# A change to a kernel

A Trainium2 kernel in Tile. Each change is traced through the code before it is run; then its result is given, and at the end why.

## The inputs

From the reference program:

~~~python
D_MODEL = 1024
BATCH = 1
SEQ = 512
DEPTH = 2
CTX_LEN = 256
GRID_W = 64
EPS = 1e-6
F_GROUPS = 4
F_GROUP_DIM = D_MODEL // 16
F_WIDTH = F_GROUPS * F_GROUP_DIM
M_HEADS = 4
M_HEAD_DIM = D_MODEL // 16
M_WIDTH = M_HEADS * M_HEAD_DIM
M_CONV_W = 3
M_CHUNK = 128
M_GATES = 2 * 2 * M_HEADS
A_HEADS = 8
A_NOPE = D_MODEL // 16
A_ROPE = D_MODEL // 32
A_V = D_MODEL // 16
A_WIDTH = A_HEADS * A_V
Q_LORA = 3 * D_MODEL // 8
KV_LORA = D_MODEL // 4
ROPE_BASE = 10000.0
Q_BLOCK = 128
D_MIX = F_WIDTH + M_WIDTH + A_WIDTH
IN_SIZES = (F_WIDTH, 2 * M_WIDTH, M_WIDTH, M_WIDTH, M_GATES, Q_LORA, KV_LORA, A_ROPE)
IN_COLS = sum(IN_SIZES)
N_EXPERTS = 16
EC_FACTOR = 2
EXPERT_FF = D_MODEL
kernel_name = "hybrid_fnet_mlstm_mla_ec_diffusion"
_drawn_inputs = setup_inputs
def setup_inputs(seed: int = 0) -> dict:
    key = jax.random.key(seed)
    ks = jax.random.split(key, 24)
    nrm = lambda k, shape, s: jax.random.normal(k, shape, jnp.float32) * s
    L, D = DEPTH, D_MODEL
    return {
        "x": nrm(ks[0], (BATCH, SEQ, D), 1.0),
        "c": nrm(ks[1], (BATCH, D), 1.0),
        "ctx": nrm(ks[2], (BATCH, CTX_LEN, D), 1.0),
        "c_ctx": nrm(ks[3], (D,), 1.0),
        "ada_w": nrm(ks[4], (L, D, 6 * D), 0.5 * D ** -0.5),
        "ada_b": nrm(ks[5], (L, 6 * D), 0.01),
        "norm1_g": 1.0 + nrm(ks[6], (L, D), 0.05),
        "norm2_g": 1.0 + nrm(ks[7], (L, D), 0.05),
        "w_in": nrm(ks[8], (L, D, IN_COLS), D ** -0.5),
        "m_conv_w": nrm(ks[9], (L, M_CONV_W, 2 * M_WIDTH), M_CONV_W ** -0.5),
        "m_conv_b": nrm(ks[10], (L, 2 * M_WIDTH), 0.01),
        "m_ib": nrm(ks[11], (L, 2, M_HEADS), 0.1),
        "m_fb": 3.0 + nrm(ks[12], (L, 2, M_HEADS), 0.5),
        "m_norm_g": 1.0 + nrm(ks[13], (L, M_WIDTH), 0.05),
        "a_qnorm_g": 1.0 + nrm(ks[14], (L, Q_LORA), 0.05),
        "a_wq_up": nrm(ks[15], (L, Q_LORA, A_HEADS * (A_NOPE + A_ROPE)), Q_LORA ** -0.5),
        "a_kvnorm_g": 1.0 + nrm(ks[16], (L, KV_LORA), 0.05),
        "a_wkv_up": nrm(ks[17], (L, KV_LORA, A_HEADS * (A_NOPE + A_V)), KV_LORA ** -0.5),
        "w_out": nrm(ks[18], (L, D_MIX, D), D_MIX ** -0.5),
        "router_w": nrm(ks[19], (L, D, N_EXPERTS), D ** -0.5),
        "e_w_gate": nrm(ks[20], (L, N_EXPERTS, D, EXPERT_FF), D ** -0.5),
        "e_w_up": nrm(ks[21], (L, N_EXPERTS, D, EXPERT_FF), D ** -0.5),
        "e_w_down": nrm(ks[22], (L, N_EXPERTS, EXPERT_FF, D), EXPERT_FF ** -0.5),
        "final_g": 1.0 + nrm(ks[23], (D,), 0.05),
    }
def setup_inputs(seed=0):
    import zlib
    import numpy as np
    out = dict(_drawn_inputs(seed))
    spreads = {}
    factors = {'ctx': 3.354,
     'ada_b': 5.25,
     'norm1_g': 4.107,
     'norm2_g': 3.535,
     'm_conv_b': 8.0,
     'm_ib': 8.0,
     'm_norm_g': 7.721,
     'a_qnorm_g': 8.0,
     'a_kvnorm_g': 8.0}
    for name, (base, spread) in spreads.items():
        noise = np.random.default_rng([zlib.crc32(name.encode()), seed]).standard_normal(out[name].shape)
        drawn = base * np.exp(spread * noise) if base else spread * noise
        out[name] = __import__('jax').numpy.asarray(drawn.astype(out[name].dtype))
    for name, factor in factors.items():
        out[name] = (out[name] * factor).astype(out[name].dtype)
    return out
~~~

## The kernel

This version passes the check below. Parts that the changes do not touch are left out, as marked.

~~~python
import math
from contextlib import ExitStack
import numpy as np
import concourse.bass as bass
import concourse.tile as tile
from concourse import mybir
F = mybir.dt.float32
R = mybir.dt.float32r
U32 = mybir.dt.uint32
AF = mybir.ActivationFunctionType
OP = mybir.AluOpType
AX = mybir.AxisListType
L = 2
D = 1024
TX = 512
TC = 256
T = TX + TC
NT = T // 128
KD = D // 128
NE = 16
CAPX = 64
CAPC = 32
CAP = CAPX + CAPC
SEGS = ((0, TX), (TX, TC))
EPS = 1e-6
BIG = 1e30
ACTS = "natural_log_exp_and_others"
V_ADAB, V_N1, V_N2, V_CW, V_CB, V_QN, V_KVN, V_MN = 0, 48, 56, 64, 76, 80, 83, 85
V_IB, V_FB, V_LAYER = 87, 88, 89
V_FG = L * V_LAYER
V_C = V_FG + 8
NV = V_C + 16
MT_MISC, MT_QK, MT_CKV, MT_CQ, MT_O = 0, 1, 5, 7, 10
NMT = 12
def _layout(a):
# ... lines 36 to 68 left out
    o["wout"] = wo.transpose(0, 3, 2, 4, 1, 5).reshape(L, 4, 128, 2048)
    wr = g["router_w"].reshape(L, KD, 128, NE).transpose(2, 0, 1, 3)
    o["wr"] = wr.reshape(128, L * KD * NE)
    o["eg"], o["eu"], o["ed"] = g["e_w_gate"], g["e_w_up"], g["e_w_down"]
    v = np.zeros((128, NV), np.float32)
    for l in range(L):
# ... lines 75 to 89 left out
    o["vec"] = v
    return {k: np.ascontiguousarray(a) for k, a in o.items()}
def _constants():
    o = {}
# ... lines 94 to 96 left out
    m = np.zeros((2, 128, 128), f32)
    m[0][s[:, None] > s[None, :]] = BIG
    m[1][s[:, None] < s[None, :]] = BIG
    o["masks"] = m.transpose(1, 0, 2).reshape(128, 256)
    cm = np.ones((40, T), f32)
    cm[:, ::128] = 0.0
    o["cmask"] = cm
    sel = np.zeros((128, 8), f32)
    for i in range(4):
        for j in range(2):
            sel[32 * i + j, j] = 1.0
    s16 = np.zeros((128, 16), f32)
    for i in range(4):
# ... lines 110 to 121 left out
    hst[64:] = np.eye(64)
    o["sel"] = np.concatenate([sel, s16, sp.reshape(128, 512), kst, hst], 1)
    rows = np.repeat(np.arange(8, dtype=f32), 64)
    colid = np.tile(np.arange(64, dtype=f32), 8)
    inv = (f32(10000.0) ** (-np.arange(8, dtype=f32) / f32(8))).astype(f32)
    ang = np.concatenate([rows[:, None] * inv, colid[:, None] * inv], -1).astype(f32)
    cs, sn = np.cos(ang).astype(f32).T, np.sin(ang).astype(f32).T
    c32 = np.concatenate([cs, cs], 0)
# ... lines 130 to 133 left out
    o["rope"] = np.concatenate([np.concatenate([one, c32, s32], 0), np.concatenate([c32, s32, one], 0)], 1)
    t = 2 * np.pi * (np.arange(512)[:, None] * np.arange(257)[None, :] % 512) / 512
    tab = np.concatenate([np.cos(t), np.sin(t)[:, 1:256]], 1) / 16.0
    o["dft"] = tab.reshape(4, 128, 512).transpose(1, 0, 2).reshape(128, 2048).astype(f32)
    j = np.arange(64)[:, None] * np.arange(64)[None, :] % 64
    c64, s64 = np.cos(2 * np.pi * j / 64), np.sin(2 * np.pi * j / 64)
    ch = np.zeros((128, 2, 3, 128))
# ... lines 141 to 145 left out
            ch[q, k, 2, q] = s64 * f
    o["ch"] = ch.reshape(128, 768).astype(f32)
    o["iota"] = np.broadcast_to(np.arange(512, dtype=f32), (128, 512))
    return {k: np.ascontiguousarray(a) for k, a in o.items()}
def weave(a, b):
    done = [False, False]
    while not all(done):
        for i, g in enumerate((a, b)):
            if not done[i]:
                try:
                    next(g)
                except StopIteration:
                    done[i] = True
VEARLY = 1
XB = 4
class _Filler:
    def __init__(self, f, layer, j):
        self.f, self.layer, self.j = f, layer, j
    def __call__(self):
        self.f(self.layer, self.j)
class _Kernel:
    def __init__(self, es, tc, io, out, dbg=None):
        self.es, self.tc, self.nc, self.io, self.out = es, tc, tc.nc, io, out
        self.dbg = dbg or {}
        self.nscr = 0
        nc = self.nc
        sb = self.sb = self.pool("sb", 1)
        self.ps = es.enter_context(tc.tile_pool(name="ps", bufs=2, space=bass.MemoryType.PSUM))
        self.dram = es.enter_context(tc.tile_pool(name="dram", bufs=1, space=bass.MemoryType.DRAM))
        nc.scalar.preload_act_table_set(ACTS)
        self.ring = self.pool("ring", 1)
        self.XT = {}
        self.vec = sb.tile([128, NV], F, name="vec")
        nc.sync.dma_start(self.vec, io["vec"])
        self.ident = sb.tile([128, 128], F, name="ident")
        nc.sync.dma_start(self.ident, io["ident"])
        self.sel = sb.tile([128, 728], F, name="sel")
        nc.sync.dma_start(self.sel, io["sel"])
        self.iota = sb.tile([128, 512], F, name="iota")
        self.ones = sb.tile([128, 128], F, name="ones")
        nc.vector.memset(self.ones, 1.0)
        nc.sync.dma_start(self.iota, io["iota"])
        self.mod = [[sb.tile([128, 2, 2], F, name=f"mod{l}_{j}") for j in range(24)] for l in range(L)]
        self.cs = sb.tile([128, KD, 32], F, name="cs")
        self.fillers = []
        self.sq = {}
    def pool(self, name, bufs, **kw):
        return self.es.enter_context(self.tc.tile_pool(name=name, bufs=bufs, **kw))
    def big(self):
        return self.ps.tile([128, 1024], F, name="big", tag="big", bufs=3)
    def small(self):
        return self.ps.tile([128, 512], F, name="sm", tag="sm", bufs=2)
    def dump(self, name, ap):
        if name in self.dbg:
            self.nc.sync.dma_start(self.dbg[name], ap)
    def mm(self, out, a, b, start, stop):
        self.nc.tensor.matmul(out, a, b, start=start, stop=stop)
    def tr(self, out, in_):
        p = in_.shape[0]
        self.nc.tensor.transpose(out, in_, self.ident[:p, :p])
    def low(self, out, x, h, eng=None):
        (eng or self.nc.vector).tensor_tensor(out=out, in0=x, in1=h.bitcast(F), op=OP.subtract)
    def copy(self, out, x):
        self.nc.scalar.activation(out, x, AF.Copy)
    def vslice(self, l, off, n=1):
        b = l * V_LAYER + off
        return self.vec[:, b:b + n]
    def newton(self, r, v, t):
        nc = self.nc
        nc.vector.scalar_tensor_tensor(t, r, -0.5, r, op0=OP.mult, op1=OP.mult)
        nc.vector.tensor_tensor(out=t, in0=t, in1=v, op=OP.mult)
        nc.vector.scalar_tensor_tensor(r, t, 1.5, r, op0=OP.add, op1=OP.mult)
    def rstd(self, r, v, t):
        nc = self.nc
        nc.scalar.activation(t, v, AF.Ln)
        nc.scalar.activation(r, t, AF.Exp, scale=-0.5)
        self.newton(r, v, t)
    def log_sigmoid(self, out, x):
        nc = self.nc
        nc.scalar.activation(out, x, AF.Abs)
        nc.scalar.activation(out, out, AF.Exp, scale=-1.0)
        nc.scalar.activation(out, out, AF.Ln, bias=1.0)
        nc.vector.scalar_tensor_tensor(out, x, 0.0, out, op0=OP.min, op1=OP.subtract)
    def place(self, i, dt=F):
        return self.sb.tile([128, XB, T], dt, name=f"X{i}", tag=f"X{i}", bufs=1)
    def load_x(self, i, src, w=slice(0, T)):
        x = self.place(i)
        for k in range(XB):
            self.XT[i * XB + k] = x[:, k]
            self.nc.sync.dma_start(x[:, k, w], src[i * XB + k, :, w])
    def scratch(self):
        self.nscr += 1
        return self.ring.tile([128, 1024], R, name="scr", tag=("wH", "wL")[self.nscr % 2], bufs=2)[:, 0:T].bitcast(F)
    def slot(self, dt=F, name="s3"):
        return self.s3.tile([128, T], dt, name=name, tag="s3", bufs=self.nslot)
    def square(self, m, x, w, scratch, eng=None):
        nc = self.nc
        eng = eng or nc.gpsimd
        sq = scratch()
        nc.scalar.activation(sq[:, w], x[:, w], AF.Square)
        s = self.sq.get(w.start, []) if m else []
        if len(s) > 1:
            eng.tensor_tensor(out=s[0][:, w], in0=s[0][:, w], in1=s[1][:, w], op=OP.add)
        self.sq[w.start] = s[0:1] + [sq]
    def rstd_cols(self, nt, dim):
        nc = self.nc
        ps = self.small()
        ends = sorted(self.sq) + [128 * nt]
        for a, b in zip(ends, ends[1:]):
            x, y = self.sq.pop(a)
            nc.vector.tensor_tensor(out=x[:, a:b], in0=x[:, a:b], in1=y[:, a:b], op=OP.add)
            for t in range(a // 128, b // 128):
                self.mm(ps[:, 2 * t:2 * t + 2], x[:, t * 128:(t + 1) * 128], self.ones[:, 0:2], True, True)
        c = self.sb.tile([128, 3, NT], F, name="rc", tag="rc", bufs=2)
        v, u, r = (c[:, i, 0:nt] for i in range(3))
        nc.vector.tensor_scalar(v, ps[:, 0:2 * nt:2], 1.0 / dim, EPS, op0=OP.mult, op1=OP.add)
        self.rstd(r, v, u)
        return r
    def spread(self, r, nt):
        ps = self.big()
        for t in range(nt):
            d = self.sb.tile([128, 128], F, name="dg", tag="dg", bufs=3)
            self.nc.vector.tensor_scalar(d, self.ident, r[:, t:t + 1], None, op0=OP.mult)
            self.mm(ps[:, t * 128:(t + 1) * 128], self.ones, d, True, True)
        return ps
    def halves(self, x, w, name="hl"):
        h, lo = self.slot(R, name + "H"), self.slot(R, name + "L")
        self.copy(h[:, w], x[:, w])
        self.low(lo[:, w], x[:, w], h[:, w])
        return h, lo
    def piece(self, src, n=2048, pool=None):
        raw = (pool or self.ring).tile([128, 2048], F, name="raw", tag="raw", bufs=4 if pool else 2)
        self.nc.sync.dma_start(raw[:, :n], src)
        return raw
    def split(self, raw, eng=None, pool=None):
        n = raw.shape[1]
        h, lo = ((pool or self.ring).tile([128, 1024], R, name=t, tag=t, bufs=2) for t in ("wH", "wL"))
        self.copy(h[:, :n], raw)
        self.low(lo[:, :n], raw, h[:, :n], eng)
        return h[:, :n], lo[:, :n]
    def fill(self, n=1):
        for _ in range(n):
            if self.fillers:
                self.fillers.pop(0)()
    def mm3(self, ps, w, h, segs, ks):
        (wh, wl), (hh, hl) = w, h
        for i, k in enumerate(ks):
            f, e = i == 0, i == len(ks) - 1
            for a, n in segs:
                self.mm(ps[:, a:a + n], wh(k), hh(k, a, n), f, False)
                self.mm(ps[:, a:a + n], wh(k), hl(k, a, n), False, False)
            for a, n in segs:
                self.mm(ps[:, a:a + n], wl(k), hh(k, a, n), False, e)
    def conditioning(self):
        nc = self.nc
        c = self.vec[:, V_C:V_C + 16].rearrange("p (k s) -> p k s", s=2)
        nc.vector.memset(self.cs.rearrange("p a b -> p (a b)"), 0.0)
        cs = self.cs[:, :, 0:2]
        nc.scalar.activation(cs, c, AF.Exp, scale=-1.0)
        nc.vector.tensor_scalar(cs, cs, 1.0, None, op0=OP.add)
        nc.vector.reciprocal(cs, cs)
        nc.vector.tensor_tensor(out=cs, in0=cs, in1=c, op=OP.mult)
    def ada(self, l, j, pool=None):
        nc = self.nc
        raw = self.piece(self.io["ada"][l, j], pool=pool)
        ps = self.small()
        for i in range(2):
            for g in range(4):
                k = 2 * g + i
                self.mm(ps[32 * g:32 * g + 32, 0:256], self.cs[:, k, :], raw[:, k * 256:(k + 1) * 256], i == 0, i == 1)
        row = self.sb.tile([128, 256], F, name="arow", tag="arow", bufs=2)
        self.copy(row, ps[:, 0:256])
# ... lines 318 to 324 left out
    def md(self, l, b, s):
        return self.mod[l][b // 2][:, b % 2, s:s + 1]
    def gain(self, l, which, p):
        nc = self.nc
        x = self.mod[l][4 + 12 * which + p]
        g = self.vslice(l, (V_N2 if which else V_N1) + 2 * p, 2)
        nc.vector.tensor_scalar(x, x, 1.0, None, op0=OP.add)
        nc.vector.tensor_tensor(out=x, in0=x, in1=g.unsqueeze(2).to_broadcast([128, 2, 2]), op=OP.mult)
    def attention(self, l):
        nc, io, tc = self.nc, self.io, self.tc
        ctxout = l < L - 1
        segs = SEGS if ctxout else SEGS[:1]
        hi = T if ctxout else TX
        nt = NT if ctxout else 4
        w = slice(0, hi)
        full = slice(0, T)
        with ExitStack() as es:
            P = lambda name, bufs=1, **kw: es.enter_context(tc.tile_pool(name=f"{name}{l}", bufs=bufs, **kw))
# ... lines 343 to 350 left out
            else:
                home = self.dram.tile([KD, 128, T], F, name=f"home{l}")
# ... lines 353 to 359 left out
            if l == 0:
                win[0] = self.piece(io["win"][l, 0])
                with tc.tile_pool(name="ada0", bufs=1, side="right") as ap:
# ... lines 363 to 367 left out
            mp = esr.enter_context(tc.tile_pool(name=f"mp{l}", bufs=1, side="right"))
            masks = mp.tile([128, 2, 128], F, name="masks")
# ... lines 370 to 386 left out
            def group(mt, sg):
                if mt // 2 not in win:
                    win.clear()
                    win[mt // 2] = self.piece(io["win"][l, mt // 2])
                wh, wl = self.split(win[mt // 2][:, 1024 * (mt % 2):1024 * (mt % 2) + 1024], nc.gpsimd)
                self.fill()
                ps = self.big()
                self.mm3(ps, (lambda k: wh[:, k * 128:(k + 1) * 128], lambda k: wl[:, k * 128:(k + 1) * 128]), hh, sg, list(range(KD)))
                return ps
# ... lines 396 to 433 left out
            va = mp.tile([128, NT, 4, 65], F, name="va")
# ... lines 435 to 437 left out
                def ckv(m):
                    ps = group(MT_CKV + m, SEGS)
                    ckvT.append(self.slot(name="ckvT"))
                    self.copy(ckvT[m], ps[:, 0:T])
                def cq(m):
                    ps = group(MT_CQ + m, segs)
                    cqT.append(self.slot(name="cqT"))
                    self.copy(cqT[m][:, w], ps[:, w])
                def gate(m):
                    ps = group(MT_O + m, segs)
                    self.log_sigmoid(so[m][:, w], ps[:, w])
                    nc.scalar.activation(so[m][:, w], so[m][:, w], AF.Exp)
# ... lines 450 to 461 left out
                def putf(t, ps):
                    self.copy(fH[t // 3][:, t % 3], ps)
                    self.low(fL[t // 3][:, t % 3], ps, fH[t // 3][:, t % 3])
# ... lines 465 to 474 left out
            def chain():
                yield from self.mlstm_rows(l, mp, gi, gf)
                yield from self.mlstm(l, mp, qk, va, masks, nt)
# ... lines 478 to 482 left out
            P = lambda name: self.em.enter_context(tc.tile_pool(name=f"{name}{l}", bufs=1, side="right"))
# ... lines 484 to 487 left out
            def done(m):
                self.square(m, self.XT[m], w, self.slot)
                self.route_block(l, m, segs)
# ... lines 491 to 506 left out
    def mlstm_rows(self, l, mp, gi, gf):
# ... lines 508 to 519 left out
        M = rw("M")
        m = mp.tile([40, 8], F, name="m")
# ... lines 522 to 527 left out
        G = [self.slot(name=f"G{d}") for d in range(2)]
        for d in range(2):
            nc.gpsimd.memset(G[d], 0.0)
        Mt = rw("Mt")
        def put(dst, q, src, scale=None):
            o = dst[0][q:q + 8, :]
            q2 = q if dst[1] is not dst[0] else 32
            for x, y in ((o[:, TX:T], src[0:8, 0:TC]), (o[:, 0:TX], src[0:8, TC:T]), (dst[1][q2:q2 + 8, 0:T][:, ::-1], src[32:40, :])):
                if scale is None:
                    nc.vector.tensor_copy(x, y)
                else:
                    nc.scalar.activation(x, y, AF.Exp, scale=scale)
        yield
        put([Mt, Mt], 0, M)
        Md = self.dram.tile([8, T], F, name=f"Md{l}")
# ... lines 543 to 545 left out
        last = ch(M)[:, :, 127:128].to_broadcast([40, NT, 128])
# ... lines 547 to 558 left out
        ar = mp.tile([40, 8], F, name="ar")
        nc.vector.tensor_tensor(out=ar[:, 0:NT], in0=m[:, 0:NT], in1=ch(M)[:, :, 127], op=OP.subtract)
        nc.scalar.activation(ar[:, 0:NT], ar[:, 0:NT], AF.Exp)
        ps = self.small()
        for i in range(4):
            self.mm(ps[:, i * 8:i * 8 + NT], self.sel[0:40, 24 + 128 * i:24 + 128 * (i + 1)], ar[:, 0:NT], True, True)
        ast = mp.tile([128, 4, 8], F, name="ast")
        nc.vector.tensor_copy(ast[:, :, 0:NT], ps[:, 0:32].rearrange("p (a b) -> p a b", b=8)[:, :, 0:NT])
        GT = mp.tile([128, NT, 2, 4, 4], F, name="GT")
# ... lines 568 to 575 left out
    def mlstm(self, l, mp, qk, va, masks, nt):
# ... lines 577 to 580 left out
        C = mp.tile([128, 2, NT, 2, 130], F, name="C")
        nc.gpsimd.memset(C.rearrange("p a b c d -> p (a b c d)"), 0.0)
        for j in range(NT - 1):
            for d in range(2):
                t = order[d][j]
                kw = mp.tile([128, 4, 64], F, name="kw", tag="kw", bufs=3)
# ... lines 587 to 602 left out
        for t in range(nt):
            sl = slice(t * 128, (t + 1) * 128)
            S = self.big()
# ... lines 606 to 609 left out
            for d in range(2):
                j = order[d].index(t)
                mb = mp.tile([128, 4, 128], F, name="mb", tag="mb", bufs=2)
# ... lines 613 to 616 left out
                E = mp.tile([128, 512], F, name="E", tag="E", bufs=2)
# ... lines 618 to 627 left out
                nm = mp.tile([128, 4, 65], F, name="nm", tag="nm", bufs=2)
                nc.vector.tensor_tensor(out=nm, in0=v4(ps[:, 512:772]), in1=col(t, d, 1).unsqueeze(2).to_broadcast([128, 4, 65]), op=OP.mult)
                nc.vector.tensor_tensor(out=nm, in0=nm, in1=v4(ps[:, 0:260]), op=OP.add)
                dn = mp.tile([128, 4], F, name="dn", tag="dn", bufs=2)
# ... lines 632 to 642 left out
    def mlstm_end(self, l, mp, so, y, nt, w):
        nc, hs = self.nc, self.hs
        ss = mp.tile([128, 3, NT * 4], F, name="ss")
        for t in range(nt):
            sq = mp.tile([128, 4, 64], F, name="sq", tag="kw", bufs=3)
# ... lines 648 to 662 left out
        nc, io = self.nc, self.io
        raw = self.piece(io["ch"], T)
# ... lines 665 to 707 left out
    def latents(self, l, src, off, w, dim):
        for k, x in enumerate(src):
            self.square(k, x, w, self.slot, self.nc.vector)
        r = self.spread(self.rstd_cols(w.stop // 128, dim), w.stop // 128)
        yield
        out = []
        for i, x in enumerate(src):
            self.nc.vector.scalar_tensor_tensor(x[:, w], x[:, w], self.vslice(l, off + i), r[:, w], op0=OP.mult, op1=OP.mult)
            out.append(self.halves(x, w, "n"))
        yield
        return out
    def rotary_keys(self, krr):
        nc = self.nc
        rk = self.slot(name="rk")
        nc.sync.dma_start(rk[64:128, :], self.io["rope"][64:128, 0:T])
        nc.vector.tensor_tensor(out=krr[64:128, :], in0=krr[64:128, :], in1=rk[64:128, :], op=OP.mult)
        ps = self.big()
        for a, n in SEGS:
            self.mm(ps[:, a:a + n], self.sel[64:128, 536:664], krr[64:128, a:a + n], True, True)
        return self.halves(ps, slice(0, T), "kr")
    def values(self, l, nkv):
        wh, wl = self.split(self.piece(self.io["wkv"][l][:, 0:1024], 1024)[:, 0:1024])
# ... lines 730 to 744 left out
    def mla(self, l, y, segs, w, nt, home):
        nc, io, tc = self.nc, self.io, self.tc
        scale = 96.0 ** -0.5
        nq, nkv, kr = self.lat
        with tc.tile_pool(name=f"ma{l}", bufs=1, side="right") as wp:
            rope = wp.tile([128, 2, T], F, name="rope")
# ... lines 751 to 782 left out
            def keys(blk):
                return (0, SEGS) if blk < 2 else (TX, SEGS[1:])
            def scores(hd, blk, i):
# ... lines 786 to 793 left out
                st = wp.tile([128, 4], F, name="st", tag="st", bufs=8)
# ... lines 795 to 801 left out
            def turn(hd, blk, i, pr):
                k0, _ = keys(blk)
                kn = (T - k0) // 128
                if i == 0:
                    pts[hd, blk] = [wp.tile([128, 6, 256], R, name="pt", tag="pt", bufs=4) for _ in range(2)]
                pt = pts[hd, blk]
                ps = self.big()
                for k in range(kn):
                    self.tr(ps[:, k * 128:(k + 1) * 128], pr[:, k0 + k * 128:k0 + (k + 1) * 128])
                pv = ps[:, 0:kn * 128].rearrange("p (a b) -> p a b", b=128)
                o = slice(i * 128, (i + 1) * 128)
                self.copy(pt[0][:, 0:kn, o], pv)
                self.low(pt[1][:, 0:kn, o], pv, pt[0][:, 0:kn, o])
            def values(hd, blk):
# ... lines 816 to 820 left out
                for k in range(kn):
                    v = vHL[hd // XB][:, hd % XB, k0 // 128 + k, :]
                    self.mm(ps, v, pt[0][:, k, :], k == 0, False)
                    self.mm(ps, v, pt[1][:, k, :], False, k == kn - 1)
                hv = wp.tile([64, 256], F, name="hv", tag="hv", bufs=2)
                self.copy(hv, ps[64:128, :])
                nc.vector.tensor_tensor(out=yr[p][64 * h:64 * h + 64, blk * 256:blk * 256 + 256], in0=ps[0:64, :], in1=hv, op=OP.add)
            units = [(hd, blk, i) for hd in range(8) for blk in range(nt // 2) for i in range(2)]
            LAG = 5
            probs = {}
            prep(0)
            for n in range(len(units) + LAG + 1):
                if n < len(units):
                    u = units[n]
                    probs[n] = scores(*u)
                    if u[1:] == (0, 1) and u[0] < 7:
                        prep(u[0] + 1)
                m = n - LAG
                if 0 <= m < len(units):
                    turn(*units[m], probs.pop(m))
                m = n - LAG - 1
                if 0 <= m < len(units) and units[m][2] == 1:
                    values(*units[m][:2])
                    if units[m][1] == nt // 2 - 1:
# ... lines 845 to 849 left out
            for k, x in enumerate(y[0:4] + [yr[p] for p in range(4)]):
                y[k] = self.halves(x, w, "y")
    def route_begin(self, l, segs):
        nc, mo = self.nc, self.mo
        wr = self.slot(name="wr")[:, 0:KD * NE].rearrange("p (k e) -> p k e", k=KD)
        nc.sync.dma_start(wr.rearrange("p k e -> p (k e)"), self.io["wr"][:, l * KD * NE:(l + 1) * KD * NE])
        ws = self.slot(name="ws")[:, 0:256].rearrange("p (k s e) -> p k s e", k=KD, s=2)
        wg = self.slot(name="wg")[:, 0:512].rearrange("p (k s e) -> p k s e", k=KD, s=2)
        nc.gpsimd.memset(wg, 0.0)
        for p in range(KD // 2):
            for s in range(len(segs)):
                q = slice(2 * p, 2 * p + 2)
                for o, j in ((ws[:, q, s, :], 12), (wg[:, q, s, 0:NE], 16)):
                    nc.vector.tensor_tensor(out=o, in0=wr[:, q, :], in1=self.mod[l][j + p][:, :, s:s + 1].to_broadcast([128, 2, NE]), op=OP.mult)
        self.wg, self.lsh = wg, []
        for s in range(len(segs)):
            ps = self.small()
            for k in range(KD):
                self.mm(ps[:, 0:NE], self.ones, ws[:, k, s, :], k == 0, k == KD - 1)
            self.lsh.append(mo.tile([128, NE], F, name=f"lsh{s}"))
            self.copy(self.lsh[s], ps[:, 0:NE])
        self.hsh = []
        for s in range(len(segs)):
            for i in range(2):
                ps = self.small()
                for k in range(4):
                    d = self.sb.tile([128, 128], F, name="dg", tag="dg", bufs=3)
                    nc.gpsimd.tensor_scalar(d, self.ident, self.md(l, 24 + 4 * i + k, s), 1.0, op0=OP.mult, op1=OP.mult)
                    self.mm(ps[:, k * 128:(k + 1) * 128], self.ones, d, True, True)
                self.hsh.append(self.slot(name="hsh")[:, 0:512])
                self.copy(self.hsh[-1], ps)
    def route_block(self, l, m, segs):
        x = self.slot(name="xg")
        for s, (a, n) in enumerate(segs):
            self.nc.scalar.activation(x[:, a:a + n], self.XT[m][:, a:a + n], AF.Copy, scale=self.md(l, 32 + m, s))
        self.xg.append(x)
        if m % 4 == 3:
            if m == 3:
                self.lps = self.big()
            for g in range(4):
                k = m - 3 + g
                for s, (a, n) in enumerate(segs):
                    self.mm(self.lps[32 * g:32 * g + 32, a:a + n], self.wg[:, k, s, :], self.XT[k][:, a:a + n], m == 3, m == KD - 1)
    def route_end(self, l, segs):
        nc, mo = self.nc, self.mo
        ctxout = len(segs) > 1
        nt = (segs[-1][0] + segs[-1][1]) // 128
        w = slice(0, 128 * nt)
        lg = self.slot(name="lg")
        self.copy(lg[:, w], self.lps[:, w])
        r = self.rstd_cols(nt, D)
        ps = self.small()
        for t in range(nt):
            self.mm(ps[:, t * NE:(t + 1) * NE], lg[:, t * 128:(t + 1) * 128], self.sel[:, 8:24], True, True)
        lv = ps[:, 0:nt * NE].rearrange("p (t e) -> p t e", e=NE)
        sm = mo.tile([128, 3, NT], F, name="sm")
        af = mo.tile([128, NT, NE], F, name="af")
        bc = lambda x: x.unsqueeze(2).to_broadcast([128, nt, NE])
        nc.vector.tensor_tensor(out=af[:, 0:nt], in0=lv, in1=bc(r), op=OP.mult)
        for s, (a, n) in enumerate(segs):
            t = slice(a // 128, (a + n) // 128)
            nc.vector.tensor_tensor(out=af[:, t], in0=af[:, t], in1=self.lsh[s].unsqueeze(1).to_broadcast([128, n // 128, NE]), op=OP.add)
        nc.vector.tensor_reduce(out=sm[:, 0, 0:nt], in_=af[:, 0:nt], axis=AX.X, op=OP.max)
        nc.vector.tensor_tensor(out=af[:, 0:nt], in0=af[:, 0:nt], in1=bc(sm[:, 0, 0:nt]), op=OP.subtract)
        nc.scalar.activation(af[:, 0:nt], af[:, 0:nt], AF.Exp)
        nc.vector.tensor_reduce(out=sm[:, 1, 0:nt], in_=af[:, 0:nt], axis=AX.X, op=OP.add)
        nc.vector.reciprocal(sm[:, 2, 0:nt], sm[:, 1, 0:nt])
        afp = mo.tile([128, 2, 96], F, name="afp")
        nc.gpsimd.memset(afp, -1.0)
        for u in range(2):
            av = afp[:, u, 0:16 * nt].rearrange("p (q e) -> p q e", e=32)[:, :, 0:NE]
            nc.vector.tensor_tensor(out=av, in0=af[:, u:nt:2], in1=sm[:, 2, u:nt:2].unsqueeze(2).to_broadcast([128, nt // 2, NE]), op=OP.mult)
        ps = self.small()
        for u in range(2):
            self.tr(ps[0:96, u * 128:(u + 1) * 128], afp[:, u, :])
        A = self.slot(name="A")[0:96, 0:256]
        nc.vector.tensor_copy(A, ps[0:96, 0:256])
        self.hd = self.dram.tile([nt * 128, D], F, name=f"hd{l}")
        for t in range(nt):
            ps = self.big()
            sl = slice(t * 128, (t + 1) * 128)
            for k in range(KD):
                self.tr(ps[:, k * 128:(k + 1) * 128], self.xg[k][:, sl])
            for i in range(2):
                h = self.slot(name="ht")[:, 0:512]
                sh, p = self.hsh[(0 if t < TX // 128 else 2) + i], ps[:, 512 * i:512 * i + 512]
                if t == 0:
                    nc.vector.scalar_tensor_tensor(h, p, r[:, t:t + 1], sh, op0=OP.mult, op1=OP.add)
                else:
                    nc.scalar.activation(h, p, AF.Copy, scale=r[:, t:t + 1])
                    nc.gpsimd.tensor_tensor(out=h, in0=h, in1=sh, op=OP.add)
                nc.sync.dma_start(self.hd[sl, 512 * i:512 * i + 512], h)
        val = mo.tile([96, CAPX], F, name="val")
        idx = mo.tile([96, CAPX], U32, name="idx")
        for j in range(CAPX // 8):
            c = slice(8 * j, 8 * j + 8)
            nc.vector.max(out=val[:, c], in_=A)
            nc.vector.max_index(out=idx[:, c], in_max=val[:, c], in_values=A)
            if j < CAPX // 8 - 1:
                nc.vector.match_replace(out=A, in_to_replace=val[:, c], in_values=A, imm_value=-1.0)
        fx = mo.tile([96, CAPX], F, name="fx")
        nc.vector.tensor_copy(fx, idx)
        mv = mo.tile([NE, 4, CAPX], F, name="mv")
        nc.vector.tensor_copy(mv[:, 0, :], val[32:48, :][:, ::-1])
        nc.vector.tensor_scalar(mv[:, 1, :], fx[32:48, :][:, ::-1], 256.0, None, op0=OP.add)
        nc.vector.tensor_tensor(out=mv[:, 2, :], in0=val[0:16, :], in1=mv[:, 0, :], op=OP.is_ge)
        nc.vector.tensor_tensor(out=mv[:, 3, :], in0=fx[0:16, :], in1=mv[:, 1, :], op=OP.subtract)
        nc.vector.tensor_tensor(out=mv[:, 3, :], in0=mv[:, 3, :], in1=mv[:, 2, :], op=OP.mult)
        nc.vector.tensor_tensor(out=fx[0:16, :], in0=mv[:, 3, :], in1=mv[:, 1, :], op=OP.add)
        nc.vector.tensor_tensor(out=val[0:16, :], in0=val[0:16, :], in1=mv[:, 0, :], op=OP.max)
        ps = self.small()
        self.tr(ps[0:64, 0:96], val)
        self.tr(ps[0:64, 96:192], fx)
        gw = mo.tile([CAP, NE], F, name="gw")
        gx = mo.tile([CAP, NE], U32, name="gx")
        ix = mo.tile([128, NE // 2], F, name="ix")
        ic = mo.tile([128, NE // 4], F, name="ic")
        nc.vector.tensor_copy(gx[0:64, :], ps[0:64, 96:112])
        if ctxout:
            nc.vector.tensor_scalar(gx[64:96, :], ps[0:32, 160:176], float(TX), None, op0=OP.add)
        nc.vector.tensor_copy(gw[0:64, :], ps[0:64, 0:16])
        for q in range(2):
            nc.vector.tensor_copy(ix[64 * q:64 * q + 64, :], ps[0:64, 96 + q:112:2])
        if ctxout:
            nc.vector.tensor_copy(gw[64:96, :], ps[0:32, 64:80])
            for q in range(4):
                nc.vector.tensor_copy(ic[32 * q:32 * q + 32, :], ps[0:32, 160 + q:176:4])
        self.routed = gw, gx, ix, ic
    def prefetch(self, l):
        i = self.npre
        self.npre += 1
        wn, e, k = self.plan[i]
        pool = ([self.er] * 4 + [self.ring] * 2 + [self.ring2] * 2)[i % 8]
        raw = pool.tile([128, 2048], F, name="raw", tag="raw", bufs=4 if pool is self.er else 2)
        if 6 <= i < 10:
            self.nc.gpsimd.tensor_copy(raw[0:1, 0:1], self.first[0:1, 0:1])
        self.nc.sync.dma_start(raw.rearrange("p (k n) -> p k n", k=2), self.io[wn][l, e, k * 128:(k + 2) * 128, :].rearrange("(k p) n -> p k n", p=128))
        self.raws.append(raw)
    def moe(self, l):
        nc, io, tc = self.nc, self.io, self.tc
        ctxout = l < L - 1
        segs = SEGS if ctxout else SEGS[:1]
        cap = CAP if ctxout else CAPX
        w = slice(0, T if ctxout else TX)
        nt = NT if ctxout else 4
        hd = self.hd
        gw, gx, ix, ic = self.routed
        with ExitStack() as es:
            P = lambda name, **kw: es.enter_context(tc.tile_pool(name=f"{name}{l}", bufs=1, **kw))
            self.ring2 = P("ring2")
            ep = P("ep")
            def gather(e):
                xe = ep.tile([CAP, D], F, name="xe", tag="xe", bufs=2)
                nc.gpsimd.indirect_dma_start(out=xe[0:cap, :], out_offset=None, in_=hd[:, :], in_offset=bass.IndirectOffsetOnAxis(ap=gx[0:cap, e:e + 1], axis=0))
                return xe
            def turn(src, name):
                h, lo = (ep.tile([128, KD, CAP], R, name=name + x, tag=name + x, bufs=2) for x in "HL")
                for i in range(2):
                    ps = self.small()
                    for k in range(4):
                        c = (4 * i + k) * 128
                        self.tr(ps[:, k * 128:k * 128 + cap], src[0:cap, c:c + 128])
                    pv = ps.rearrange("p (k c) -> p k c", c=128)[:, :, 0:cap]
                    ks = slice(4 * i, 4 * i + 4)
                    self.copy(h[:, ks, 0:cap], pv)
                    self.low(lo[:, ks, 0:cap], pv, h[:, ks, 0:cap])
                return h, lo
            def product(wname, e, x, mid=None):
                xh, xl = x
                ps = self.big()
                halves = (slice(0, 512), slice(512, 1024))
                ws = {}
                def term(t, k, i, f, z):
                    for c in halves:
                        self.mm(ps[0:cap, c], t[:, k, 0:cap], ws[k][i][:, c], f, z)
                for k in range(KD):
                    if k % 2 == 0:
                        raw = self.raws.pop(0)
                        if self.npre < len(self.plan):
                            self.prefetch(l)
                    self.nsplit += 1
                    wh, wl = self.split(raw[:, k % 2 * 1024:k % 2 * 1024 + 1024], nc.gpsimd if k in (2, 5) or self.nsplit <= 2 else None, (self.ring, self.ring2)[self.nsplit // 2 % 2])
                    ws[k] = wh, wl
                    term(xh, k, 0, k == 0, False)
                    if k > 0:
                        for j in ((0, 1) if k == 1 else (k,)):
                            term(xl, j, 0, False, False)
                        term(xh, k - 1, 1, False, False)
                    if k == KD - 1:
                        term(xh, k, 1, False, True)
                    if k == KD - 4 and mid:
                        mid()
                return ps
            def hidden(pg, pu, last):
                sg = ep.tile([CAP, D], F, name="sg", tag="sg", bufs=1)
                silu = nc.scalar.activation(sg[0:cap, :], pg[0:cap, :], AF.Silu)
                if last:
                    with tc.issue_after(silu.ins):
                        nc.scalar.preload_act_table_set(ACTS)
                nc.vector.tensor_tensor(out=sg[0:cap, :], in0=sg[0:cap, :], in1=pu[0:cap, :], op=OP.mult)
                return sg
            def scatter(tok, sel, s, last):
                a, n = SEGS[s]
                for m in range(KD):
                    ps = self.small()[:, 0:n]
                    c = slice(m * 128, (m + 1) * 128)
                    self.mm(ps, tok[0][:, c], sel, True, False)
                    self.mm(ps, tok[1][:, c], sel, False, True)
                    x = self.XT[m][:, a:a + n]
                    nc.vector.scalar_tensor_tensor(x, ps, self.md(l, 40 + m, s), x, op0=OP.mult, op1=OP.add)
                    if last:
                        self.square(m, self.XT[m], slice(a, a + n), self.scratch)
                if last and s == len(segs) - 1:
                    self.rc = self.rstd_cols(nt, D)
            yt = [None, None]
            def collect(e, ps):
                for s in range(len(segs)):
                    rows, per = (slice(0, 64), 2) if s == 0 else (slice(64, 96), 4)
                    size = rows.stop - rows.start
                    q = e % per
                    if q == 0:
                        yt[s] = [ep.tile([128, D], R, name=f"y{s}", tag=f"y{s}{i}", bufs=2 if s == 0 else 1) for i in range(2)]
                    h, lo = yt[s]
                    o = slice(size * q, size * (q + 1))
                    nc.scalar.activation(h[o, :], ps[rows, :], AF.Copy, scale=gw[rows, e:e + 1])
                    nc.vector.scalar_tensor_tensor(lo[o, :], ps[rows, :], gw[rows, e:e + 1], h[o, :].bitcast(F), op0=OP.mult, op1=OP.subtract)
                    if q == per - 1:
                        n = SEGS[s][1]
                        oh = ep.tile([128, 512], R, name="oh", tag="oh", bufs=1)
                        nc.vector.tensor_scalar(oh[:, 0:n], self.iota[:, 0:n], (ix, ic)[s][:, e // per:e // per + 1], None, op0=OP.is_equal)
                        scatter((h, lo), oh[:, 0:n], s, e == NE - 1)
            self.first = gather(0)
            x = turn(self.first, "x")
            xe = {1: gather(1)}
            for _ in range(2):
                self.prefetch(l)
            nx = {}
            def turnx(e):
                if e < NE:
                    nx["x"] = turn(xe.pop(e), "x")
                    if e + 1 < NE:
                        xe[e + 1] = gather(e + 1)
            def turnh(sg):
                nx["h"] = turn(sg, "h")
            pg = product("eg", 0, x)
            for e in range(NE):
                sg = hidden(pg, product("eu", e, x, lambda: turnx(e + 1)), e == NE - 1)
                if e + 1 < NE:
                    x = nx["x"]
                    pg = product("eg", e + 1, x, lambda: turnh(sg))
                else:
                    turnh(sg)
                collect(e, product("ed", e, nx["h"]))
    def finish(self):
        nc, tc = self.nc, self.tc
        w = slice(0, TX)
        with tc.tile_pool(name="fin", bufs=1) as fp:
            for k in range(KD):
                nc.scalar.activation(self.XT[k][:, w], self.XT[k][:, w], AF.Copy, scale=self.vec[:, V_FG + k:V_FG + k + 1])
            for t in range(TX // 128):
                ps = self.big()
                sl = slice(t * 128, (t + 1) * 128)
                for k in range(KD):
                    self.tr(ps[:, k * 128:(k + 1) * 128], self.XT[k][:, sl])
                y = fp.tile([128, D], F, name="y", tag="y", bufs=4)
                for i in range(2):
                    c = slice(512 * i, 512 * i + 512)
                    if i == 0:
                        nc.scalar.activation(y[:, c], ps[:, c], AF.Copy, scale=self.rc[:, t:t + 1])
                    else:
                        nc.vector.tensor_scalar(y[:, c], ps[:, c], self.rc[:, t:t + 1], None, op0=OP.mult)
                    nc.sync.dma_start(self.out[sl, c], y[:, c])
    def build(self):
        self.plan = [(n, e, k) for e, n in [(0, "eg")] + [x for e in range(NE) for x in ((e, "eu"), (e + 1, "eg"), (e, "ed")) if x[0] < NE] for k in range(0, KD, 2)]
        self.raws, self.nsplit, self.ring2 = [], 0, None
        for l in range(L):
            with ExitStack() as self.em:
                self.attention(l)
                self.moe(l)
        self.finish()
def kernel(**inputs):
    import concourse.bacc as bacc
    from concourse.bass_utils import run_bass_kernel_spmd
    arrays = {**_layout(inputs), **_constants()}
    nc = bacc.Bacc("TRN2", target_bir_lowering=False, num_devices=1)
    io = {k: nc.dram_tensor(f"in_{k}", a.shape, F, kind="ExternalInput").ap() for k, a in arrays.items()}
    out = nc.dram_tensor("out_y", (TX, D), F, kind="ExternalOutput").ap()
    with tile.TileContext(nc) as tc:
        with ExitStack() as es:
            _Kernel(es, tc, io, out).build()
    r = run_bass_kernel_spmd(nc, [{f"in_{k}": a for k, a in arrays.items()}], core_ids=[0])
    return np.ascontiguousarray(np.asarray(r.results[0]["out_y"]).reshape(1, TX, D))
~~~

## The check

Each version is built for the chip and then run in the instruction-level simulator with its race detector on. The run must end, and the outputs must be finite and agree with the reference within bounds. A version can fail by a data race, a semaphore race, a deadlock, NaN or inf, wrong values, a read of memory that it has not written, or a refusal by the build. The simulator fills memory that was never written with NaN and refuses most reads of bytes that still belong to an earlier tile. Tile gives a tile its slot at its first write; tiles of one tag take their slots in the order in which the code first writes them, while other ready work may be reordered; a deadlock over slots is found when the kernel is built.

## Change 1, to the kernel above

~~~diff
--- before.py
+++ after.py
@@ -158,6 +158,7 @@
                     done[i] = True
 VEARLY = 1
 XB = 4
+HALVES = (slice(0, 512), slice(512, 1024))
 class _Filler:
     def __init__(self, f, layer, j):
         self.f, self.layer, self.j = f, layer, j
@@ -978,12 +979,13 @@
     def prefetch(self, l):
         i = self.npre
         self.npre += 1
-        wn, e, k = self.plan[i]
+        wn, e, k, c = self.plan[i]
+        nk = 2048 // (c.stop - c.start)
         pool = ([self.er] * 4 + [self.ring] * 2 + [self.ring2] * 2)[i % 8]
         raw = pool.tile([128, 2048], F, name="raw", tag="raw", bufs=4 if pool is self.er else 2)
         if 6 <= i < 10:
             self.nc.gpsimd.tensor_copy(raw[0:1, 0:1], self.first[0:1, 0:1])
-        self.nc.sync.dma_start(raw.rearrange("p (k n) -> p k n", k=2), self.io[wn][l, e, k * 128:(k + 2) * 128, :].rearrange("(k p) n -> p k n", p=128))
+        self.nc.sync.dma_start(raw.rearrange("p (k n) -> p k n", k=nk), self.io[wn][l, e, k * 128:(k + nk) * 128, c].rearrange("(k p) n -> p k n", p=128))
         self.raws.append(raw)
     def moe(self, l):
         nc, io, tc = self.nc, self.io, self.tc
@@ -1014,22 +1016,42 @@
                     self.copy(h[:, ks, 0:cap], pv)
                     self.low(lo[:, ks, 0:cap], pv, h[:, ks, 0:cap])
                 return h, lo
+            def parts(raw, k):
+                self.nsplit += 1
+                return self.split(raw[:, k % 2 * 1024:k % 2 * 1024 + 1024], nc.gpsimd if k in (2, 5) or self.nsplit <= 2 else None, (self.ring, self.ring2)[self.nsplit // 2 % 2])
+            def product_by_halves(x, after):
+                xh, xl = x
+                ps = self.big()
+                late = []
+                for i in range(8):
+                    if i % 2 == 0:
+                        raw = self.raws.pop(0)
+                    wh, wl = parts(raw, i)
+                    now, then = [], []
+                    for j in range(2):
+                        k = 2 * (i % 4) + j
+                        f = slice(512 * j, 512 * j + 512)
+                        now.append((xh, k, wh[:, f], k == 0, False))
+                        (now if i else then).append((xl, k, wh[:, f], False, False))
+                        then.append((xh, k, wl[:, f], False, k == KD - 1))
+                    for c, terms in ((HALVES[i // 4], now), (HALVES[max(i - 1, 0) // 4], late), (HALVES[1], then if i == 7 else [])):
+                        for t, k, m, f, z in terms:
+                            self.mm(ps[0:cap, c], t[:, k, 0:cap], m, f, z)
+                    late = then
+                    after(i, ps)
             def product(wname, e, x, mid=None):
                 xh, xl = x
                 ps = self.big()
-                halves = (slice(0, 512), slice(512, 1024))
                 ws = {}
                 def term(t, k, i, f, z):
-                    for c in halves:
+                    for c in HALVES:
                         self.mm(ps[0:cap, c], t[:, k, 0:cap], ws[k][i][:, c], f, z)
                 for k in range(KD):
                     if k % 2 == 0:
                         raw = self.raws.pop(0)
                         if self.npre < len(self.plan):
                             self.prefetch(l)
-                    self.nsplit += 1
-                    wh, wl = self.split(raw[:, k % 2 * 1024:k % 2 * 1024 + 1024], nc.gpsimd if k in (2, 5) or self.nsplit <= 2 else None, (self.ring, self.ring2)[self.nsplit // 2 % 2])
-                    ws[k] = wh, wl
+                    ws[k] = parts(raw, k)
                     term(xh, k, 0, k == 0, False)
                     if k > 0:
                         for j in ((0, 1) if k == 1 else (k,)):
@@ -1048,36 +1070,52 @@
                         nc.scalar.preload_act_table_set(ACTS)
                 nc.vector.tensor_tensor(out=sg[0:cap, :], in0=sg[0:cap, :], in1=pu[0:cap, :], op=OP.mult)
                 return sg
-            def scatter(tok, sel, s, last):
+            def scatter(s, sel, ms, last=False):
                 a, n = SEGS[s]
-                for m in range(KD):
+                for m in ms:
                     ps = self.small()[:, 0:n]
                     c = slice(m * 128, (m + 1) * 128)
-                    self.mm(ps, tok[0][:, c], sel, True, False)
-                    self.mm(ps, tok[1][:, c], sel, False, True)
+                    self.mm(ps, yt[s][0][:, c], sel, True, False)
+                    self.mm(ps, yt[s][1][:, c], sel, False, True)
                     x = self.XT[m][:, a:a + n]
                     nc.vector.scalar_tensor_tensor(x, ps, self.md(l, 40 + m, s), x, op0=OP.mult, op1=OP.add)
                     if last:
                         self.square(m, self.XT[m], slice(a, a + n), self.scratch)
-                if last and s == len(segs) - 1:
-                    self.rc = self.rstd_cols(nt, D)
             yt = [None, None]
-            def collect(e, ps):
-                for s in range(len(segs)):
-                    rows, per = (slice(0, 64), 2) if s == 0 else (slice(64, 96), 4)
-                    size = rows.stop - rows.start
+            kinds = ((0, slice(0, 64), 2), (1, slice(64, 96), 4))[:len(segs)]
+            def weigh(e, ps, c):
+                for s, rows, per in kinds:
                     q = e % per
-                    if q == 0:
+                    if q == 0 and c.start == 0:
                         yt[s] = [ep.tile([128, D], R, name=f"y{s}", tag=f"y{s}{i}", bufs=2 if s == 0 else 1) for i in range(2)]
                     h, lo = yt[s]
+                    size = rows.stop - rows.start
                     o = slice(size * q, size * (q + 1))
-                    nc.scalar.activation(h[o, :], ps[rows, :], AF.Copy, scale=gw[rows, e:e + 1])
-                    nc.vector.scalar_tensor_tensor(lo[o, :], ps[rows, :], gw[rows, e:e + 1], h[o, :].bitcast(F), op0=OP.mult, op1=OP.subtract)
-                    if q == per - 1:
-                        n = SEGS[s][1]
-                        oh = ep.tile([128, 512], R, name="oh", tag="oh", bufs=1)
-                        nc.vector.tensor_scalar(oh[:, 0:n], self.iota[:, 0:n], (ix, ic)[s][:, e // per:e // per + 1], None, op0=OP.is_equal)
-                        scatter((h, lo), oh[:, 0:n], s, e == NE - 1)
+                    nc.scalar.activation(h[o, c], ps[rows, c], AF.Copy, scale=gw[rows, e:e + 1])
+                    nc.vector.scalar_tensor_tensor(lo[o, c], ps[rows, c], gw[rows, e:e + 1], h[o, c].bitcast(F), op0=OP.mult, op1=OP.subtract)
+            def onehot(e, s, per):
+                n = SEGS[s][1]
+                oh = ep.tile([128, 512], R, name="oh", tag="oh", bufs=2)[:, 0:n]
+                nc.vector.tensor_scalar(oh, self.iota[:, 0:n], (ix, ic)[s][:, e // per:e // per + 1], None, op0=OP.is_equal)
+                return oh
+            def collect(e, ps):
+                weigh(e, ps, slice(0, D))
+                for s, rows, per in kinds:
+                    if e % per == per - 1:
+                        scatter(s, onehot(e, s, per), range(KD))
+            def collect_last(i, ps):
+                e = NE - 1
+                if i == 5:
+                    weigh(e, ps, HALVES[0])
+                    self.oh = [onehot(e, s, per) for s, _, per in kinds]
+                elif i >= 6:
+                    for s, _, _ in kinds:
+                        scatter(s, self.oh[s], range(2 * i - 12, 2 * i - 10), True)
+                if i == 7:
+                    weigh(e, ps, HALVES[1])
+                    for s, _, _ in kinds:
+                        scatter(s, self.oh[s], range(4, 8), True)
+                    self.rc = self.rstd_cols(nt, D)
             self.first = gather(0)
             x = turn(self.first, "x")
             xe = {1: gather(1)}
@@ -1099,7 +1137,10 @@
                     pg = product("eg", e + 1, x, lambda: turnh(sg))
                 else:
                     turnh(sg)
-                collect(e, product("ed", e, nx["h"]))
+                if e + 1 < NE:
+                    collect(e, product("ed", e, nx["h"]))
+                else:
+                    product_by_halves(nx["h"], collect_last)
     def finish(self):
         nc, tc = self.nc, self.tc
         w = slice(0, TX)
@@ -1120,7 +1161,8 @@
                         nc.vector.tensor_scalar(y[:, c], ps[:, c], self.rc[:, t:t + 1], None, op0=OP.mult)
                     nc.sync.dma_start(self.out[sl, c], y[:, c])
     def build(self):
-        self.plan = [(n, e, k) for e, n in [(0, "eg")] + [x for e in range(NE) for x in ((e, "eu"), (e + 1, "eg"), (e, "ed")) if x[0] < NE] for k in range(0, KD, 2)]
+        self.plan = [(n, e, k, slice(0, D)) for e, n in [(0, "eg")] + [x for e in range(NE) for x in ((e, "eu"), (e + 1, "eg"), (e, "ed")) if x[0] < NE] for k in range(0, KD, 2)][:-4]
+        self.plan += [("ed", NE - 1, k, c) for c in HALVES for k in range(0, KD, 4)]
         self.raws, self.nsplit, self.ring2 = [], 0, None
         for l in range(L):
             with ExitStack() as self.em:
~~~

### Trace

1. The diff, hunk by hunk.
- `HALVES`: two module-level column slices, 0:512 and 512:1024.
- `prefetch`: a plan entry gains `c`. `nk = 2048 // width` is 2 or 4, which changes the DMA source and the view of `raw`.
- `parts`: the old increment of `nsplit` and split, moved into a helper. It takes `wH`/`wL` tiles from `ring` or `ring2`.
- `product_by_halves`: a new loop over one `big` PSUM tile that calls `after(i, ps)` in each trip.
- `product`: uses `HALVES` and `parts`.
- `scatter`: takes a range of m, reads `yt[s]`, and no longer calls `rstd_cols`.
- `weigh`, `onehot`, `collect`, `collect_last`: `y0*`/`y1*` are written by column half, `oh` goes to bufs=2, and the last scatter is spread over i=6 and i=7.
- Call site: expert 15 uses the new path in both layers.
- `build`: the last four plan entries become two halves with two k groups each.

2. Plan and DMA. There are 16 each of eg, eu and ed, so 48 products and 192 entries. The last four are ed 15; `[:-4]` drops them and four replace them. They are k=0,4 of half 0, then k=0,4 of half 1. With width 512, nk=4, and `[128,4,512]` fills 2048 columns. The source rows are k*128 to (k+4)*128. Shapes match.

3. Does omitting `prefetch` in the new product starve `raws`? `6 <= i < 10` reads `self.first`, and two prefetches follow the gather, so about eight entries run ahead. At most four are left after 188 pops, so all are already issued. The initial setting of `npre` is in a left-out part.

4. Weight indices. For i=0 the raw columns 0:1024 hold k=0,1; i=1 gives 2,3; i=2 takes the next raw with 4,5; i=3 gives 6,7; i=4 starts half 1 at k=0. `k = 2 * (i % 4) + j` agrees.

5. PSUM flags. i=0: `now` is xh·wh for k=0 (start) and k=1, on bank 0. The xl·wh and xh·wl terms wait in `then`. i=1: `now` has k=2,3, and `late` goes to `HALVES[0]`. i=4: `now` starts bank 1, while `late` from i=3 goes to `HALVES[3 // 4]` = half 0 and stops at k=7. i=7: `now`, `late` on `HALVES[6 // 4]` = half 1, then `then` on half 1 with the stop last. Each k receives all three terms. The inner loop rebinds `f` and `k` only after the tuples are built. The two groups sit in different banks, so one start does not clear the other's bits, as the Trainium skill's PSUM page states for `first_mm`.

6. Is half 0 complete when `weigh(e, ps, HALVES[0])` reads it at i=5? Its last matmul is issued at i=4. Tile tracks that dependency, and this closes it.

7. `yt`: for e=15, q is 1 (s=0) and 3 (s=1). The tiles exist from e=14 and e=12, whose `weigh` calls covered all 1024 columns. At i=5 columns 0:512 of the last rows are written, and scatter with m=0..3 reads only those. m=4..7 follow the second `weigh`. No unwritten bytes are read. The ranges `2*i-12 .. 2*i-10` are 0,1 at i=6 and 2,3 at i=7, so each m occurs once.

8. `oh`: layer 0 holds two tiles at once and bufs=2 allows it. It adds 2 KiB per partition. The total cannot be formed, because some pools are left out.

9. Slots. `self.scratch` takes `ring` tiles of tags `wH`/`wL`, two slots each, and the same tags serve `split`. Can a later split be blocked by squares that stay alive? In `square`, m=0 makes the running sum `s[0]`, which lives until the matmuls of `rstd_cols`. `nscr` alternates the tag on each call.

10. The earlier order has to be squared with this model first. There, layer 0 did eight squares for s=0 and then eight for s=1. Both running sums fall on the same tag, call it A (calls 1 and 9), and call 11 needs A again. That looks like a cycle, but the s=0 sum needs only s=0 squares. The vector add and matmuls of `rstd_cols` for columns 0:512 become ready without call 11. The `sm` tiles ahead of its `ps` are freed by `scalar_tensor_tensor`, not by squares. So ready work may go ahead, free the s=0 sum, and call 11 proceeds. No split followed. The count is resolved.

11. The new order in layer 0, two segments. At i=6, `collect_last` runs `scatter(0, ..., 0,1, True)` and then `scatter(1, ..., 0,1, True)`. The scratches are: s0m0 on tag A, s0m1 on B, s1m0 on A, s1m1 on B. Both A slots of `ring` now hold running sums, one for key 0 and one for key 512. The B slots can free, since `s[0] += s[1]` depends only on existing tiles.

12. Which pool does the split at i=7 use? `nsplit` begins at 0, and layer 0 makes 48·8 = 384 splits. At i=7 `nsplit` is 384, and 384//2%2 = 0, so the pool is `ring`. (At i=6 it is 383//2%2 = 1, `ring2`; the `ring` tiles of i=3 and i=4 are released by matmuls at i=4 and i=5.) The split needs one `wH` and one `wL` in `ring`, so it needs tag A, whichever of the two that is.

13. Can a running sum be released first? The one for key 0 is freed after `rstd_cols` reads it, which needs the adds of all m up to 7. m=4..7 read `yt[0]` columns 512:1024, written by `weigh(e, ps, HALVES[1])`. That reads bank 1 after the i=7 matmuls, which read the split of i=7. That split waits for tag A. The same holds for key 512. The cycle is closed, and the reordering of step 10 cannot break it, since neither segment can finish on its own.

14. Is it dependent on `nscr` parity or on unseen `nsplit` changes? Parity only names A. If the i=7 split were in `ring2`, m=2 of s=0 would still ask for A while both sums wait for their own m=2 or later squares. Stuck again.

15. Layer 1 has one segment: one sum on A leaves a slot for the split, which its matmuls release. That layer would be sound, but layer 0 is built first.

16. Weighing. Arithmetic, flags, DMA shapes and first writes close. The slot cycle in layer 0 holds on every schedule, because tiles of a tag are first written in code order and two `ring` slots of one tag are pinned by sums that need the third tile. Tile allocates slots while scheduling at build time, so the build should report a deadlock before any simulation.

Verdict before the run: it deadlocks (chance of passing: 4 in 100).

### Result

The version deadlocked.

~~~text
DeadlockException: Deadlock detected!
Tile raw_11077 (needed by I-11078, InstDMACopy from kernel.py::279) is waiting for a slot of tag 'raw' (without tag= or offset=, a tile's tag is its name) of pool 'ring' (bufs=2); all of that tag's slots are held by raw_10989, raw_10995.
Tile wL_10768 (needed by I-10770, InstTensorTensor from kernel.py::208) is waiting for a slot of tag 'wL' (without tag= or offset=, a tile's tag is its name) of pool 'ring' (bufs=2); all of that tag's slots are held by scr_10747, scr_10759.
Tile scr_10804 (needed by I-10805, InstActivation from kernel.py::246) is waiting for a slot of tag 'wH' of pool 'ring' (bufs=2); all of that tag's slots are held by scr_10790, wH_10767.
If the tiles on a line above must be live at the same time, raise bufs= for their tag or give some of them another tag.
  line 1179, in kernel: with tile.TileContext(nc) as tc:
~~~

## Trying a fix

Steps 11 to 13 found this: tag A is `wL`, `scr_10747` and `scr_10759` are the running sums of keys 0 and 512, and `wL_10768` is the split at `i == 7`. Squaring both segments into one scratch tile pins only one slot.

~~~diff
--- before.py
+++ after.py
@@ -1080,6 +1080,6 @@
                     x = self.XT[m][:, a:a + n]
                     nc.vector.scalar_tensor_tensor(x, ps, self.md(l, 40 + m, s), x, op0=OP.mult, op1=OP.add)
-                    if last:
-                        self.square(m, self.XT[m], slice(a, a + n), self.scratch)
+                    if last and s == len(segs) - 1:
+                        self.square(m, self.XT[m], w, self.scratch)
             yt = [None, None]
             kinds = ((0, slice(0, 64), 2), (1, slice(64, 96), 4))[:len(segs)]
~~~

With one key, layer 0 pins one `wL` slot and the split takes the other. The waiting square on `wH` can be added without a new tile, so its slot frees. Both segments of each m are scattered before its square, and `w` fits the 768 scratch columns. No space is added; values stay the same element by element. Left-out code or a fault hidden behind the deadlock remains the risk, a small one. Chance of passing: 90 in 100.

The patched version passed the check.

The patched version passed, which bears out that one shared running sum in layer 0 leaves the split its slot; it was not run on a chip. It cures the fault and keeps the column halves. What it gives up is an overlap: a square of segment 0 now also waits for segment 1's scatter of the same m. A third slot for `wH` and `wL` in `ring` would be another place, with its space unproven.

## Why change 1 failed

The deciding rule comes from the code and the message: a tag of `ring` has two slots, and a running sum keeps its slot until its last reader, in `rstd_cols`, after m=7. In the earlier kernel all of the layer's splits came before these squares, and segment 0 could finish without segment 1, so its sum could be freed.

On a chip. The build stops while the instructions are being ordered, so no program exists and nothing reaches a chip.

The trace in hindsight. Steps 11 to 13 decided it, and they hold: the message names `ring` as the pool and shows that tag A was `wL`.

Step 3 rested on prefetches that start in left-out lines. Step 12's count assumed that no unseen line resets `nsplit` during layer 0's 384 splits, which the named pool supports. Step 14's `ring2` case was not run. The pass of the patched version supports step 15 for layer 1 and settles the doubts about indices, flags and the space for `oh`. No second fault appeared.

To carry over. When work that keeps a running sum is moved ahead of work that takes tiles of the same tag, count per tag and pool the accumulators that stay live across the move, and check that a slot remains for the tiles they wait on, which may use it in turn. Interleaving segments can double that count.
